# A change to a kernel

A Trainium2 kernel in Tile. Each change is traced through the code before it is run; then its result is given, and at the end why.

## The inputs

From the reference program:

~~~python
D_MODEL = 1024
BATCH = 1
SEQ = 1024
DEPTH = 1
D_MIX = D_MODEL
D_POOL = D_MIX // 2
D_LRU = D_MIX - D_POOL
POOL_WINDOWS = (2, 4, 8, 16)
N_POOL_GROUPS = len(POOL_WINDOWS)
POOL_GROUP_WIDTH = D_POOL // N_POOL_GROUPS
LRU_HEADS = 8
LRU_BLOCK = D_LRU // LRU_HEADS
CONV_WIDTH = 4
LRU_C = 8.0
D_FF = 4 * D_MODEL
PLE_DIM = 256
RMS_EPS = 1e-6
D_IN_PROJ = D_POOL + D_LRU + D_LRU
MIX_WIDTH = D_MODEL
ATTN_WIDTH = MIX_WIDTH // 2
SSM_WIDTH = MIX_WIDTH - ATTN_WIDTH
HEAD_DIM = 64
N_HEADS = ATTN_WIDTH // HEAD_DIM
DILATED_BRANCHES = ((128, 1), (512, 4), (2048, 16))
BLOCK = 128
SSM_GROUP = 16
N_SSM_GROUPS = SSM_WIDTH // SSM_GROUP
STATE_DIM = 64
D_FF_2 = 2816
IN_WIDTH = 3 * ATTN_WIDTH + SSM_WIDTH
NORM_EPS = 1e-6
DT_MIN = 1e-3
DT_MAX = 1e-1
_drawn_inputs = setup_inputs
def setup_inputs(seed=0):
    out = dict(first_inputs(seed))
    for name, value in second_inputs(seed + 1).items():
        if name != "x":
            out[name + "_2"] = value
    return out
def setup_inputs(seed=0):
    import zlib
    import numpy as np
    out = dict(_drawn_inputs(seed))
    spreads = {}
    factors = {'pool_b': 5.984,
     'conv_b': 5.14,
     'gate_a_b': 62.697,
     'gate_x_b': 43.799,
     'norm_ple_g': 8.0,
     'b_ple_gate': 64.0,
     'a_re_2': 200.0,
     'b_glu_2': 25.201,
     'ffn2_post_g_2': 3.535,
     'a_im_2': 35.368,
     'log_dt_2': 42.384,
     'b_re_2': 48.152,
     'b_im_2': 49.736,
     'c_re_2': 48.632,
     'c_im_2': 49.256}
    for name, (base, spread) in spreads.items():
        noise = np.random.default_rng([zlib.crc32(name.encode()), seed]).standard_normal(out[name].shape)
        drawn = base * np.exp(spread * noise) if base else spread * noise
        out[name] = __import__('jax').numpy.asarray(drawn.astype(out[name].dtype))
    for name, factor in factors.items():
        out[name] = (out[name] * factor).astype(out[name].dtype)
    return out
~~~

## The kernel

This version passes the check below. Parts that the changes do not touch are left out, as marked.

~~~python
from contextlib import ExitStack
import numpy as np
import concourse.bass as bass
import concourse.bacc as bacc
import concourse.tile as tile
from concourse import mybir
from concourse.bass_utils import run_bass_kernel_spmd
from concourse.masks import make_identity
F32 = mybir.dt.float32
F32R = mybir.dt.float32r
I32 = mybir.dt.int32
AF = mybir.ActivationFunctionType
ALU = mybir.AluOpType
PSUM = bass.MemoryType.PSUM
DRAM = bass.MemoryType.DRAM
P = 128
S = 1024
D = 1024
NT = S // P
H = 512
EPS = 1e-6
WINDOWS = (2, 4, 8, 16)
NEG = -1.0e30
NW = 5
NF = 22
LN2_HI, LN2_LO = 0.693359375, -2.12194440e-4
MAGIC = 12582912.0
VECS = (("norm_mix_g", 8), ("norm_mlp_g", 8), ("norm_ple_g", 8), ("ffn1_pre_g_2", 8), ("mix_pre_g_2", 8),
        ("ffn2_pre_g_2", 8), ("pool_b", 4), ("pool_scale", 4), ("conv_w", 16), ("conv_b", 4),
        ("gate_a_b", 4), ("gate_x_b", 4), ("lru_L", 4), ("b_glu_2", 4))
COL = {}
for _name, _n in VECS:
    COL[_name] = sum(COL_N for _, COL_N in VECS[: len(COL)])
NVEC = sum(n for _, n in VECS)
def up_pieces(w, starts):
    k = w.shape[0] // P
    return np.stack([w[:, c : c + P].reshape(k, P, P).transpose(1, 0, 2).reshape(P, k * P) for c in starts])
def half_pieces(w, c0):
    return np.stack([w[r : r + 256, c0 : c0 + H].reshape(2, P, H).transpose(1, 0, 2).reshape(P, 2 * H)
                     for r in range(0, w.shape[0], 256)])
def row_pieces(w):
    return w.reshape(-1, P, D)
def layout(a):
    a = {k: np.asarray(v) for k, v in a.items()}
    z = {}
    z["x"] = a["x"].reshape(S, D)
    z["vecs"] = np.concatenate([a[n].reshape(k, P) for n, k in VECS])
    z["rows"] = np.stack([a[n].reshape(D) for n in ("b_ple_gate", "norm_final_g", "ffn1_post_g_2", "mix_post_g_2",
                                                    "ffn2_post_g_2")])
    z["w_in"] = up_pieces(a["w_in"][0], range(0, 1536, P))
    z["w_out"] = row_pieces(a["w_out"][0])
    bd = np.zeros((P, 2, 4, P), np.float32)
    for n, name in enumerate(("gate_a_w", "gate_x_w")):
        for h in range(8):
            o = (h % 2) * 64
            bd[o : o + 64, n, h // 2, o : o + 64] = a[name][0, h]
    z["gates"] = bd.reshape(P, D)
    z["pool_w"] = a["pool_w"][0].transpose(1, 0, 2).reshape(P, H)
    z["w_up"] = up_pieces(a["w_up"][0], range(0, 4096, P))
    z["w_down"] = row_pieces(a["w_down"][0])
    z["pT"] = np.ascontiguousarray(a["p"][0, 0].T)
    z["w_proj"] = np.concatenate([half_pieces(a["w_ple_proj"][0], c) for c in (0, H)])
    z["w_gate"] = np.concatenate([half_pieces(a["w_ple_gate"][0], c) for c in (0, H)])
    for n in (1, 2):
        z["f%d_in" % n] = up_pieces(a["ffn%d_w_in_2" % n][0], range(0, 5632, P))
        z["f%d_out" % n] = row_pieces(a["ffn%d_w_out_2" % n][0])
    w = a["w_mix_in_2"][0]
    z["w_qk"] = up_pieces(w, [o + P * j for j in range(4) for o in (0, 512)])
    z["w_u"] = half_pieces(w, 1536)
    z["w_v"] = half_pieces(w, 1024)
    z["w_glu"] = up_pieces(a["w_glu_2"][0], range(0, 512, P))
    z["w_mo"] = row_pieces(a["w_mix_out_2"][0])
    dup = lambda v: np.concatenate([v, v], 0)
    z["s5a"] = np.concatenate([dup(a["a_re_2"][0].T), dup(a["a_im_2"][0].T),
                               np.broadcast_to(a["log_dt_2"][0], (P, 32))], 1)
    gp = lambda n, order: a[n][0].transpose(order).reshape(64, 512)
    br, bi = gp("b_re_2", (1, 0, 2)), gp("b_im_2", (1, 0, 2))
    cr, ci = gp("c_re_2", (2, 0, 1)), gp("c_im_2", (2, 0, 1))
    z["s5w"] = np.stack([np.concatenate([np.concatenate(v, 0) for v in w], 1)
                         for w in (((br, bi), (bi, br)), ((cr, ci), (ci, cr)))])
    z["s5d"] = np.ascontiguousarray(a["d_skip_2"][0].reshape(32, 16).T)
    dist = np.arange(P)[:, None] + 896 - np.arange(1024)[None, :]
    cnt = (dist <= 128) * 1 + ((dist % 4 == 0) & (dist <= 512)) * 1 + (dist % 16 == 0) * 1
    cnt = np.where(dist >= 0, cnt, 0)
    lnc = np.where(cnt > 0, np.log(np.maximum(cnt, 1)), NEG)
    z["bias"] = np.stack([-(2.0 ** -(h + 1)) * dist + lnc for h in range(8)]).astype(np.float32)
    return z
class Model:
    def __init__(self, ctx, tc, a, out):
        self.tc, self.nc, self.a, self.out = tc, tc.nc, a, out
        pool = lambda n, b, **k: ctx.enter_context(tc.tile_pool(name=n, bufs=b, **k))
        self.pc = pool("c", 1)
        self.pu = pool("u", 24)
        self.pw = pool("w", NW)
        self.pr = pool("r", 4)
        self.pt = pool("t", 5)
        self.psm = pool("sm", 8)
        self.pd = pool("d", 1, space=DRAM)
        self.ps = pool("ps", 8, space=PSUM)
    def u(self, name, dt=F32, shape=None, tag="u"):
        n = {"u": 24, "x": 8, "s": 4, "g": 1}[tag]
        return self.pu.tile(shape or [P, D], dt, name=name, tag=tag, bufs=n)
    def tmp(self, name, shape=None, dt=F32):
        return self.pt.tile(shape or [P, H], dt, name=name, tag="t")
    def sm(self, name, n=1):
        return self.psm.tile([P, n], F32, name=name, tag="s%d" % n, bufs=8 if n < 16 else 1)
    def bank(self, name="b"):
        return self.ps.tile([P, H], F32, name=name, tag="b")
    def consts(self):
        nc, a = self.nc, self.a
        self.idn = self.pc.tile([P, P], F32, name="idn")
        make_identity(nc, self.idn)
        self.mh = self.pc.tile([P, 1], F32, name="mh")
        nc.vector.memset(self.mh, -0.5)
        raw = self.tmp("vraw", [NVEC, P])
        nc.sync.dma_start(out=raw, in_=a["vecs"])
        pp = self.bank()
        nc.tensor.transpose(pp[:, :NVEC], raw, self.idn[:NVEC, :NVEC])
        self.cv = self.pc.tile([P, NVEC], F32, name="cv")
        nc.vector.tensor_copy(self.cv, pp[:, :NVEC])
    def c(self, name, k=0):
        j = COL[name] + k
        return self.cv[:, j : j + 1]
    def raw(self, src, shape=None, name="raw"):
        r = self.pr.tile([P] + (shape or [D]), F32, name=name, tag="raw")
        self.nc.sync.dma_start(out=r, in_=src)
        return r
    def plan(self):
        a = self.a
        q = []
        def add(name, which, k=None):
            for j in which:
                q.append((a[name][j], k))
        add("w_in", (4, 5, 8, 9, 6, 7, 10, 11, 2, 3, 0, 1), 8)
        add("w_out", (4, 5, 6, 7, 2, 3, 0, 1))
        for j in range(17):
            if j < 16:
                add("w_up", (2 * j, 2 * j + 1), 8)
            if j > 0:
                add("w_down", (2 * j - 2, 2 * j - 1))
        for n in range(2):
            add("w_proj", (n,), 2)
            add("w_gate", range(4 * n, 4 * n + 4), 2)
        def ffn(n):
            for j in range(NF // 2):
                for f in (2 * j, 2 * j + 1):
                    add("f%d_in" % n, (f, NF + f), 8)
                if 0 < j < NF // 2 - 1:
                    add("f%d_out" % n, (2 * j - 2, 2 * j - 1))
            add("f%d_out" % n, range(NF - 4, NF))
        ffn(1)
        add("w_qk", (0, 1), 8)
        add("w_u", range(4), 2)
        add("w_qk", range(2, 8), 8)
        add("w_v", range(4), 2)
        add("w_glu", range(4), 4)
        add("w_mo", (4, 5, 6, 7, 0, 1, 2, 3))
        ffn(2)
        self.queue, self.ahead, self.at = q, [], 0
    def fetch(self, src, k):
        nc = self.nc
        n = src.shape[-1]
        r = self.raw(src, [n])
        shape = [P, k, n // k] if k else [P, n]
        h = self.pw.tile(shape, F32R, name="wh", tag="wh")
        l = self.pw.tile(shape, F32R, name="wl", tag="wl")
        if k:
            r = r.rearrange("p (k f) -> p k f", k=k)
        nc.scalar.activation(h, r, AF.Copy)
        nc.gpsimd.tensor_tensor(l, r, h.bitcast(F32), op=ALU.subtract)
        return h, l
    def prefetch(self, n):
        while self.at < len(self.queue) and len(self.ahead) < n:
            self.ahead.append(self.fetch(*self.queue[self.at]))
            self.at += 1
    def take(self, m):
        self.prefetch(m)
        r, self.ahead = self.ahead[:m], self.ahead[m:]
        self.prefetch(NW - m)
        return r
    def rstd(self, src):
        nc = self.nc
        ss = self.sm("ss")
        junk = self.tmp("junk", [P, D], mybir.dt.bfloat16)
        nc.scalar.activation(junk, src, AF.Square, accum_out=ss)
        v = self.sm("v")
        nc.vector.tensor_scalar(out=v, in0=ss, scalar1=1.0 / D, scalar2=EPS, op0=ALU.mult, op1=ALU.add)
        r = self.sm("r")
        nc.gpsimd.tensor_tensor(r, v, self.mh, op=ALU.pow)
        return r
    def norm(self, src):
        nc = self.nc
        ss = self.sm("ss")
        xs = self.u("xs", tag="s")
        nc.scalar.activation(xs, src, AF.Square, accum_out=ss)
        v = self.sm("v")
        nc.vector.tensor_scalar(out=v, in0=ss, scalar1=1.0 / D, scalar2=EPS, op0=ALU.mult, op1=ALU.add)
        r = self.sm("r")
        nc.gpsimd.tensor_tensor(r, v, self.mh, op=ALU.pow)
        nc.vector.tensor_scalar(out=xs, in0=src, scalar1=r, scalar2=None, op0=ALU.mult)
        return xs
    def new_z(self, whole=False):
        if whole:
            f = [[self.u("zf", F32R) for _ in range(8)] for _ in range(2)]
            return lambda m, k, sl: f[m][k][:, sl]
        h = [[], []]
        def get(m, k, sl):
            n = sl.start // H
            if not h[n]:
                h[n] += [self.u("z", F32R, [P, 2, H]) for _ in range(8)]
            return h[n][k][:, m, slice(sl.start - n * H, sl.stop - n * H, sl.step)]
        return get
    def z_half(self, z, half, xs, gain):
        nc = self.nc
        sl = slice(half * H, half * H + H)
        for k in range(8):
            pp = self.bank()
            for q in range(4):
                nc.tensor.transpose(pp[:, q * P : (q + 1) * P], xs[q][:, k * P : (k + 1) * P], self.idn)
            g = self.c(gain, k)
            zh = z(0, k, sl)
            nc.scalar.activation(zh, pp, AF.Copy, scale=g)
            nc.vector.scalar_tensor_tensor(out=z(1, k, sl), in0=pp, scalar=g, in1=zh.bitcast(F32),
                                           op0=ALU.mult, op1=ALU.subtract)
    def norm_all(self, X, gain):
        z = self.new_z()
        for half in range(2):
            self.z_half(z, half, [self.norm(X[half * 4 + q]) for q in range(4)], gain)
        return z
    def ups(self, pieces, z, first=False):
        nc = self.nc
        nk = pieces[0][0].shape[1]
        def mm(pp, w, m, k, n, st, sp):
            nc.tensor.matmul(pp[n], w[:, k, :], z(m, k, slice(n * H, n * H + H)), start=st, stop=sp)
        if first:
            res = [[None, None] for _ in pieces]
            for n in range(2):
                for r, (wh, wl) in zip(res, pieces):
                    r[n] = self.bank()
                    for k in range(nk):
                        mm(r, wh, 0, k, n, k == 0, False)
                        mm(r, wh, 1, k, n, False, False)
                        mm(r, wl, 0, k, n, False, k == nk - 1)
            return res
        res = []
        for wh, wl in pieces:
            pp = [self.bank(), self.bank()]
            for k in range(nk):
                for n in range(2):
                    mm(pp, wh, 0, k, n, k == 0, False)
                for n in range(2):
                    mm(pp, wh, 1, k, n, False, False)
                for n in range(2):
                    mm(pp, wl, 0, k, n, False, k == nk - 1)
            res.append(pp)
        return res
    def down(self, hs, ws, X, init=False, done=None):
        nc = self.nc
        nf = len(hs)
        for t in range(NT):
            pp = [self.bank(), self.bank()]
            ts = slice(t * P, (t + 1) * P)
            for f in range(nf):
                hh, hl = hs[f]
                wh, wl = ws[f]
                for w in (wh, wl):
                    for n in range(2):
                        nc.tensor.matmul(pp[n], hh[:, ts], w[:, n * H : (n + 1) * H],
                                         start=f == 0 and w is wh, stop=False)
                for n in range(2):
                    nc.tensor.matmul(pp[n], hl[:, ts], wh[:, n * H : (n + 1) * H],
                                     start=False, stop=f == nf - 1)
            for n in range(2):
                sl = slice(n * H, n * H + H)
                if init:
                    nc.scalar.activation(X[t][:, sl], pp[n], AF.Copy)
                else:
                    nc.vector.tensor_tensor(X[t][:, sl], pp[n], X[t][:, sl], op=ALU.add)
            if done:
                done(t)
    def pool_in(self, g, pp):
        nc = self.nc
        w = WINDOWS[g]
        u = self.u("pu", tag="s")
        for n in range(2):
            nc.scalar.activation(u[:, n * H : (n + 1) * H], pp[n], AF.Copy)
        s, sh = u, 1
        while sh < w:
# ... lines 289 to 293 left out
        nc.vector.scalar_tensor_tensor(out=d[:, w - 1 :], in0=s[:, w - 1 :], scalar=1.0 / w,
                                       in1=u[:, w - 1 :], op0=ALU.mult, op1=ALU.subtract)
        e = self.sm("pe", 16)
        nc.vector.tensor_tensor(e[:, : w - 1], s[:, : w - 1], self.cnt[:, : w - 1], op=ALU.mult)
        nc.vector.tensor_tensor(d[:, : w - 1], e[:, : w - 1], u[:, : w - 1], op=ALU.subtract)
        return d
    def pool_out(self, g, d):
        nc = self.nc
        hi, lo = self.u("yh", F32R), self.u("yl", F32R)
        for n in range(2):
            sl = slice(n * H, n * H + H)
            q = self.bank()
            nc.tensor.matmul(q, self.pw_sb[:, g, :], d[:, sl], start=True, stop=True)
            y = self.tmp("py")
            nc.vector.tensor_scalar(out=y, in0=q, scalar1=self.c("pool_b", g), scalar2=self.c("pool_scale", g),
                                    op0=ALU.add, op1=ALU.mult)
            nc.scalar.activation(hi[:, sl], y, AF.Copy)
            nc.vector.tensor_tensor(lo[:, sl], y, hi.bitcast(F32)[:, sl], op=ALU.subtract)
        return hi, lo
    def lru_in(self, j, pp, pg):
        nc = self.nc
        u, xb = self.u("lu", tag="x"), self.u("xb", tag="s")
        for n in range(2):
            sl = slice(n * H, n * H + H)
            nc.scalar.activation(u[:, sl], pp[n], AF.Copy)
        nc.vector.tensor_scalar(out=xb, in0=u, scalar1=self.c("conv_w", 12 + j), scalar2=self.c("conv_b", j),
                                op0=ALU.mult, op1=ALU.add)
# ... lines 321 to 328 left out
    def lru_gates(self, st):
        nc = self.nc
        for s in st:
            j, xb = s["j"], s["xb"]
            r, i = s["r"], s["i"] = self.u("lr"), self.u("li")
            for n in range(2):
                sl = slice(n * H, n * H + H)
                for wt, bias, o in ((self.bda, "gate_a_b", r), (self.bdx, "gate_x_b", i)):
                    q = self.bank()
                    nc.tensor.matmul(q, wt[:, j, :], xb[:, sl], start=True, stop=True)
                    nc.scalar.activation(o[:, sl], q, AF.Sigmoid, bias=self.c(bias, j))
    def lru_out(self, st):
        nc = self.nc
        for s in st:
# ... lines 343 to 345 left out
            nc.scalar.activation(th, r, AF.Tanh, scale=self.nc8[:, j : j + 1])
            nc.gpsimd.tensor_tensor(s["i"], s["i"], s["xb"], op=ALU.mult)
            nc.vector.tensor_tensor(r, av, av, op=ALU.mult)
            nc.vector.scalar_tensor_tensor(out=th, in0=r, scalar=1.0, in1=th, op0=ALU.add, op1=ALU.mult)
# ... lines 350 to 352 left out
        for s in st:
# ... lines 354 to 357 left out
            nc.vector.tensor_tensor(th, th, s["gl"], op=ALU.mult)
            res.append(self.hilo(th))
        return res
    def mix_consts(self):
# ... lines 362 to 367 left out
        self.cnt = self.pc.tile([P, 16], F32, name="cnt")
        for t in range(15):
            nc.gpsimd.memset(self.cnt[:, t : t + 1], 1.0 / (t + 1))
        L = self.cv[:, COL["lru_L"] : COL["lru_L"] + 4]
        t = [self.pc.tile([P, 4], F32, name="ls%d" % k) for k in range(5)]
# ... lines 373 to 384 left out
        self.c8 = self.pc.tile([P, 4], F32, name="c8")
        self.nc8 = self.pc.tile([P, 4], F32, name="nc8")
        nc.vector.scalar_tensor_tensor(out=self.c8, in0=t[3], scalar=-16.0, in1=t[4], op0=ALU.mult, op1=ALU.add)
        nc.vector.tensor_scalar(out=self.nc8, in0=self.c8, scalar1=-1.0, scalar2=None, op0=ALU.mult)
    def mixer1(self):
        nc, a = self.nc, self.a
        X = [self.u("X", tag="x") for _ in range(NT)]
        for t in range(NT):
            nc.sync.dma_start(out=X[t], in_=a["x"][t * P : (t + 1) * P, :])
            if t == 3:
                self.prefetch(2)
        z = self.new_z()
        for half in range(2):
            self.z_half(z, half, [self.norm(X[half * 4 + q]) for q in range(4)], "norm_mix_g")
        y = {}
        st = []
        for jj in range(2):
            ul = self.ups(self.take(2), z, first=jj == 0)
            if jj == 0:
                self.mix_consts()
            else:
                self.lru_gates(st)
            ug = self.ups(self.take(2), z)
            st = [self.lru_in(2 * jj + f, ul[f], ug[f]) for f in range(2)]
            if jj == 0:
                st0 = st
            else:
                y[4], y[5] = self.lru_out(st0)
        u1 = [self.pool_in(2 + f, pp) for f, pp in enumerate(self.ups(self.take(2), z))]
        self.lru_gates(st)
        u0 = [self.pool_in(f, pp) for f, pp in enumerate(self.ups(self.take(2), z))]
        y[6], y[7] = self.lru_out(st)
        X = [self.u("X", tag="x") for _ in range(NT)]
        self.down([y[4], y[5]], self.take(2), X, init=True)
        y[3], y[2] = self.pool_out(3, u1[1]), self.pool_out(2, u1[0])
        y[1], y[0] = self.pool_out(1, u0[1]), self.pool_out(0, u0[0])
        for k in (6, 2):
            self.down([y[k], y[k + 1]], self.take(2), X)
        def residual(t):
            r = self.raw(a["x"][t * P : (t + 1) * P, :], name="xr")
            nc.gpsimd.tensor_tensor(X[t], X[t], r, op=ALU.add)
        self.down([y[0], y[1]], self.take(2), X, done=residual)
        return X
    def relu2(self, pp):
        nc = self.nc
        hh, hl = self.u("hh", F32R), self.u("hl", F32R)
        for n in range(2):
            sl = slice(n * H, n * H + H)
            r = self.tmp("r")
            nc.scalar.activation(r, pp[n], AF.Relu)
            nc.vector.tensor_tensor(r, r, r, op=ALU.mult)
            nc.scalar.activation(hh[:, sl], r, AF.Copy)
            nc.vector.tensor_tensor(hl[:, sl], r, hh.bitcast(F32)[:, sl], op=ALU.subtract)
        return hh, hl
    def mlp(self, X, aside={}):
        z = self.norm_all(X, "norm_mlp_g")
        prev = None
        for j in range(16):
            ups = self.ups(self.take(2), z, first=j == 0)
            hs = [self.relu2(pp) for pp in ups]
            if prev:
                self.down(prev, self.take(2), X)
            if j in aside:
                aside[j]()
            prev = hs
        self.down(prev, self.take(2), X)
    def ple(self, X, done=None):
        nc, a = self.nc, self.a
        pth = [self.u("pth", F32R) for _ in range(2)]
        ptl = [self.u("ptl", F32R) for _ in range(2)]
        for k in range(2):
            pt = self.raw(a["pT"][k * P : (k + 1) * P, :])
            nc.scalar.activation(pth[k], pt, AF.Copy)
            nc.gpsimd.tensor_tensor(ptl[k], pt, pth[k].bitcast(F32), op=ALU.subtract)
        gb = self.bcast(a["rows"][0], "bple")
        for n in range(2):
            (wh, wl), = self.take(1)
            pj = []
            for t in range(NT):
                ts = slice(t * P, (t + 1) * P)
                pp = self.bank()
                for k in range(2):
                    nc.tensor.matmul(pp, pth[k][:, ts], wh[:, k, :], start=k == 0, stop=False)
                    nc.tensor.matmul(pp, pth[k][:, ts], wl[:, k, :], start=False, stop=False)
                    nc.tensor.matmul(pp, ptl[k][:, ts], wh[:, k, :], start=False, stop=k == 1)
                if t % 2 == 0:
                    pj2 = self.u("pj", shape=[P, 2, H])
                nc.scalar.activation(pj2[:, t % 2, :], pp, AF.Copy)
                pj.append(pj2[:, t % 2, :])
            if n == 0:
                z = self.norm_all(X, "norm_ple_g")
            ws = self.take(4)
            sl = slice(n * H, n * H + H)
            for t in range(NT):
                ts = slice(t * P, (t + 1) * P)
                pp = self.bank()
                self.tokmm(pp, z, ts, ws)
                s = self.tmp("sg")
                nc.vector.tensor_tensor(s, pp, gb[:, sl], op=ALU.add)
                nc.scalar.activation(s, s, AF.Sigmoid)
                nc.gpsimd.tensor_tensor(s, s, pj[t], op=ALU.mult)
                nc.vector.tensor_tensor(X[t][:, sl], X[t][:, sl], s, op=ALU.add)
                if n == 1 and done:
                    done(t)
    def tokmm(self, pp, z, ts, ws):
        nc = self.nc
        for k in range(8):
            wh, wl = ws[k // 2]
            zh, zl = z(0, k, ts), z(1, k, ts)
            nc.tensor.matmul(pp, zh, wh[:, k % 2, :], start=k == 0, stop=False)
            nc.tensor.matmul(pp, zh, wl[:, k % 2, :], start=False, stop=False)
            nc.tensor.matmul(pp, zl, wh[:, k % 2, :], start=False, stop=k == 7)
    def bcast(self, v, name):
        t = self.u(name, tag="g")
        self.nc.sync.dma_start(out=t, in_=v.partition_broadcast(P))
        return t
    def spill(self, name):
        return [self.pd.tile([P, D], F32, name="%s%d" % (name, t), tag="%s%d" % (name, t)) for t in range(NT)]
    def enter2(self, X):
        nc = self.nc
        self.xd = self.spill("xa")
        gf, xs = [], []
        z = self.new_z()
        def done(t):
            if t == 0:
                gf.append(self.raw(self.a["rows"][1].partition_broadcast(P), name="gfin"))
            r = self.rstd(X[t])
            nc.vector.scalar_tensor_tensor(out=X[t], in0=X[t], scalar=r, in1=gf[0], op0=ALU.mult, op1=ALU.mult)
            nc.sync.dma_start(out=self.xd[t], in_=X[t])
            xs.append(self.norm(X[t]))
            if t % 4 == 3:
                self.z_half(z, t // 4, xs[t - 3 : t + 1], "ffn1_pre_g_2")
        return done, z
    def residual(self, Y, t, G, xin, xout):
        nc = self.nc
        x = self.raw(xin[t], name="xr")
        r = self.rstd(Y[t])
        nc.vector.scalar_tensor_tensor(out=Y[t], in0=Y[t], scalar=r, in1=G, op0=ALU.mult, op1=ALU.mult)
        nc.vector.tensor_tensor(x, x, Y[t], op=ALU.add)
        nc.sync.dma_start(out=xout[t], in_=x)
        return x
    def swiglu(self, pg, pu):
        nc = self.nc
        hh, hl = self.u("hh", F32R), self.u("hl", F32R)
        for n in range(2):
            sl = slice(n * H, n * H + H)
            s = self.tmp("sw")
            nc.scalar.activation(s, pg[n], AF.Silu)
            nc.vector.tensor_tensor(s, s, pu[n], op=ALU.mult)
            nc.scalar.activation(hh[:, sl], s, AF.Copy)
            nc.vector.tensor_tensor(hl[:, sl], s, hh.bitcast(F32)[:, sl], op=ALU.subtract)
        return hh, hl
    def ffn(self, z, done):
        Y = [self.u("Y", tag="x") for _ in range(NT)]
        prev = []
        nj = NF // 2
        for j in range(nj):
            hs = []
            for f in range(2):
                pg, pu = self.ups(self.take(2), z, first=j == 0)
                hs.append(self.swiglu(pg, pu))
            if 0 < j < nj - 1:
                self.down(prev, self.take(2), Y, init=j == 1)
                prev = []
            prev += hs
        self.down(prev, self.take(4), Y, done=lambda t: done(Y, t))
    def half_scale(self, row, name):
        g = self.bcast(self.a["rows"][row], name)
        self.nc.scalar.activation(g, g, AF.Copy, scale=0.5)
        return g
    def exp_acc(self, x, n, nw):
        v = self.nc.vector
        T = lambda k: self.sv[:, n + k * nw : n + (k + 1) * nw]
# ... lines 558 to 560 left out
        v.tensor_scalar(out=a, in0=a, scalar1=MAGIC, scalar2=None, op0=ALU.add)
        v.tensor_scalar(out=a, in0=a, scalar1=MAGIC, scalar2=None, op0=ALU.subtract)
        v.scalar_tensor_tensor(out=r, in0=a, scalar=-LN2_HI, in1=r, op0=ALU.mult, op1=ALU.add)
        v.scalar_tensor_tensor(out=r, in0=a, scalar=-LN2_LO, in1=r, op0=ALU.mult, op1=ALU.add)
# ... lines 565 to 572 left out
        v.tensor_tensor(s2, p, s1, op=ALU.add)
        v.tensor_scalar(out=s1, in0=s1, scalar1=1.0, scalar2=None, op0=ALU.subtract)
        v.tensor_tensor(p, p, s1, op=ALU.add)
        return p, s2
    def s5_small(self):
# ... lines 578 to 581 left out
        par = self.psm.tile([P, 96], F32, name="s5a", tag="s5a", bufs=1)
        nc.sync.dma_start(out=par, in_=a["s5a"])
        are, aim, ldt = par[:, 0:32], par[:, 32:64], par[:, 64:96]
        small = lambda name, n=32: self.psm.tile([P, n], F32, name=name, tag=name, bufs=1)
        _, dt = self.exp_acc(ldt, 0, 32)
# ... lines 587 to 599 left out
        v.tensor_scalar(out=n, in0=n, scalar1=MAGIC, scalar2=None, op0=ALU.add)
        v.tensor_scalar(out=n, in0=n, scalar1=MAGIC, scalar2=None, op0=ALU.subtract)
        left = 2 * np.pi
        for bits in (5, 13, 21, None):
            c = left if bits is None else np.floor(left * 2.0 ** bits) / 2.0 ** bits
            left -= c
            v.scalar_tensor_tensor(out=ang, in0=n, scalar=-float(c), in1=ang, op0=ALU.mult, op1=ALU.add)
# ... lines 607 to 628 left out
        for d in range(1, 8):
            o, q = slice(32 * d + 32, 32 * d + 64), slice(32 * d, 32 * d + 32)
            v.tensor_tensor(t1, pr[:, q], pr[:, 32:64], op=ALU.mult)
            v.tensor_tensor(t2, pi[:, q], pi[:, 32:64], op=ALU.mult)
            v.tensor_tensor(pr[:, o], t1, t2, op=ALU.subtract)
            v.tensor_tensor(t1, pr[:, q], pi[:, 32:64], op=ALU.mult)
            v.tensor_tensor(t2, pi[:, q], pr[:, 32:64], op=ALU.mult)
            v.tensor_tensor(pi[:, o], t1, t2, op=ALU.add)
        fr, fi, den = cm1, cs, sv2[:, 960:992]
        v.tensor_tensor(t1, are, are, op=ALU.mult)
# ... lines 639 to 641 left out
        v.tensor_tensor(t1, nr, are, op=ALU.mult)
# ... lines 643 to 645 left out
        v.tensor_tensor(t1, ni, are, op=ALU.mult)
# ... lines 647 to 666 left out
        self.sxy = self.pd.tile([P, 4, 512], F32, name="sxy", tag="sxy")
        nc.sync.dma_start(out=self.sxy[:, 0:2, :], in_=xb)
        nc.sync.dma_start(out=self.sxy[:, 2:4, :], in_=xc)
        self.sd = [self.pd.tile([4, P, D], F32, name="s5_%d" % e, tag="s5_%d" % e) for e in range(8)]
        dsk = self.psm.tile([16, 32], F32, name="dsk", tag="dsk", bufs=1)
        nc.sync.dma_start(out=dsk, in_=a["s5d"])
        self.dsk = dsk
    def s5_eighth(self, e):
# ... lines 675 to 677 left out
        xy = self.psm.tile([P, 4, 64], F32, name="xy", tag="xy", bufs=1)
# ... lines 679 to 681 left out
        def power(t, d0):
            t = t.rearrange("p (d g) -> p g d", g=32)[:, gs, d0 : d0 + 8]
            return t.unsqueeze(3).broadcast_to([P, 4, 8, 16])
        f4 = lambda t: t.rearrange("p (g d c) -> p g d c", g=4, c=16)
        def combine(t, p0, a, b, op):
            x = self.tmp("s5e")
            nc.vector.tensor_tensor(f4(t), over(a), power(self.pwr, p0), op=ALU.mult)
            nc.gpsimd.tensor_tensor(f4(x), over(b), power(self.pwi, p0), op=ALU.mult)
            nc.vector.tensor_tensor(t, t, x, op=op)
# ... lines 691 to 693 left out
        pp = self.bank()
# ... lines 695 to 707 left out
        pp = self.bank()
# ... lines 709 to 738 left out
        nc.sync.dma_start(out=dr[3], in_=cs.rearrange("p a g c -> p (a g c)"))
    def s5_u(self, z, ws):
        nc = self.nc
        self.ut = [self.u("ut", shape=[P, 8, 8, 16]) for _ in range(4)]
# ... lines 743 to 752 left out
    def s5_main(self, e, Y):
        nc = self.nc
        L = []
# ... lines 756 to 762 left out
        B, C, MU, T = L
        U = MU[:, 1, :]
        ut = self.ut[e // 2].rearrange("p g d c -> p (g d c)")
        w = self.u("s5t", shape=[P, 2, H])
        pp = self.bank()
# ... lines 768 to 782 left out
        G = B.rearrange("p a (g c) -> p a g c", g=4)
# ... lines 784 to 787 left out
        pp = self.bank()
# ... lines 789 to 796 left out
    def s5_out(self, Y):
        nc = self.nc
        yt = self.u("yt")
        y3 = yt.rearrange("p (c t) -> p t c", t=8)
        for n in range(2):
            pp = self.bank()
            for k in range(4):
                nc.tensor.transpose(pp[:, k * P : (k + 1) * P],
                                    Y[:, 4 * n + k].rearrange("p g c -> p (g c)"), self.idn)
            nc.vector.tensor_copy(y3[:, 4 * n : 4 * n + 4, :], pp.rearrange("p (t c) -> p t c", t=4))
        return yt
    def hilo(self, t, tag="u"):
        hi, lo = self.u("hi", F32R, tag=tag), self.u("lo", F32R, tag=tag)
        self.nc.scalar.activation(hi, t, AF.Copy)
        self.nc.gpsimd.tensor_tensor(lo, t, hi.bitcast(F32), op=ALU.subtract)
        return hi, lo
    def glu(self, ys):
        nc = self.nc
        self.ssm = [self.pd.tile([P, S], F32, name="ssm%d" % k, tag="ssm%d" % k) for k in range(4)]
        y2 = [self.hilo(y) for y in ys]
        z = lambda m, k, sl: y2[k][m][:, sl]
        for j in range(2):
            ups = self.ups(self.take(2), z)
            for f in range(2):
# ... lines 821 to 826 left out
                nc.sync.dma_start(out=self.ssm[k], in_=ys[k])
    def qk(self, z, pieces, tag, first=False):
        nc = self.nc
        res = []
        for pp, scale in zip(self.ups(pieces, z, first=first), (0.125, 1.0)):
            t = self.u("qk", tag=tag)
            for n in range(2):
                nc.scalar.activation(t[:, n * H : n * H + H], pp[n], AF.Copy, scale=scale)
            res.append(t)
        return res
    def v_proj(self, z, ws):
        nc = self.nc
        self.V = []
        for t in range(NT):
            pp = self.bank()
            self.tokmm(pp, z, slice(t * P, (t + 1) * P), ws)
            if t % 2 == 0:
                v2 = self.u("v", tag="x", shape=[P, 2, 8, 64])
                self.V.append(v2)
            nc.scalar.activation(v2[:, t % 2], pp.rearrange("p (h e) -> p h e", h=8), AF.Copy)
    def heads_in(self, q, k):
        nc = self.nc
        kl = self.u("kl", F32R)
        res = []
        for a in range(2):
            me, other = slice(64 * a, 64 * a + 64), slice(64 - 64 * a, 128 - 64 * a)
            qq, kd = self.u("qq", F32R), self.u("kd", F32R)
            nc.scalar.activation(qq[me], q[me], AF.Copy)
            nc.scalar.activation(kd[me], k[me], AF.Copy)
            nc.scalar.activation(kd[other], k[me], AF.Copy)
            nc.gpsimd.tensor_tensor(qq[other], q[me], qq.bitcast(F32)[me], op=ALU.subtract)
            nc.gpsimd.tensor_tensor(kl[me], k[me], kd.bitcast(F32)[me], op=ALU.subtract)
            res.append((qq, kd, kl[me], me))
        return res
    def softmax(self, ops, bias, half):
        nc = self.nc
        qq, kd, kl, me = ops
        if half:
            ps = [self.u("P") for _ in range(4)]
        else:
            two = [self.u("P", shape=[P, 2, H]) for _ in range(2)]
            ps = [two[c // 2][:, c % 2] for c in range(4)]
        mx, den = self.sm("mx", 8), self.sm("den", 4)
        for c, p in enumerate(ps):
            qb = 4 * half + c
            w = (qb + 1) * P
            o = 896 - qb * P
            cuts = [0, w] if w <= H else ([0, 384, w] if w < 896 else [0, H, w])
            init = -3.0e38
            for n, (k0, k1) in enumerate(zip(cuts, cuts[1:])):
                pp = self.bank()[:, : k1 - k0]
                qs = slice(qb * P, (qb + 1) * P)
                nc.tensor.matmul(pp, qq[:, qs], kd[:, k0:k1], start=True, stop=False)
                nc.tensor.matmul(pp, qq[me, qs], kl[:, k0:k1], start=False, stop=True)
                m = mx[:, c : c + 1] if n == len(cuts) - 2 else mx[:, 4 + c : 5 + c]
                nc.vector.tensor_tensor_reduce(out=p[:, k0:k1], in0=pp, in1=bias[:, o + k0 : o + k1], scale=1.0,
                                               scalar=init, op0=ALU.add, op1=ALU.max, accum_out=m)
                init = m
            nc.vector.tensor_scalar(out=mx[:, c : c + 1], in0=mx[:, c : c + 1], scalar1=-1.0, scalar2=None,
                                    op0=ALU.mult)
# ... lines 887 to 889 left out
        return ps
    def values(self, h, ps, half, at):
        nc = self.nc
        po = self.bank("po")
        me = slice(64 * (h % 2), 64 * (h % 2) + 64)
        last = 4 * half + 3
        for kt in range(last + 1):
            c0 = max(0, kt - 4 * half)
            sl = slice(c0 * P, H)
            pp = self.bank()
            for c in range(c0, 4):
                nc.tensor.transpose(pp[:, c * P : (c + 1) * P], ps[c][:, kt * P : (kt + 1) * P], self.idn)
            pt = self.tmp("pt")
            if kt % 2:
                nc.vector.tensor_copy(pt[:, sl], pp[:, sl])
            else:
                nc.scalar.activation(pt[:, sl], pp[:, sl], AF.Copy)
            nc.tensor.matmul(po[me, sl], self.V[kt // 2][:, kt % 2, h, :], pt[:, sl], start=kt == 0, stop=kt == last)
        nc.scalar.activation(at[me, half * H : half * H + H], po[me], AF.Copy)
    def attention(self, qk):
        at, late = [], []
        ops = [self.heads_in(*qk[0])]
        for j in range(4):
            at.append(self.u("at"))
            for a in range(2):
                h = 2 * j + a
                bias = self.raw(self.a["bias"][h], name="bias")
                if a == 0 and j < 3:
                    ops.append(self.heads_in(*qk[j + 1]))
                for half in range(2):
                    ps = self.softmax(ops[j][a], bias, half)
                    late.append((h, ps, half, at[j]))
                    if len(late) > 2:
                        self.values(*late.pop(0))
# ... lines 924 to 926 left out
    def mixer2(self, z, done, dbg=False):
        nc = self.nc
        qk = [self.qk(z, self.take(2), "s", first=True)]
        self.s5_u(z, self.take(4))
        ys = []
        for q in range(4):
            Y = self.u("s5y", shape=[P, 8, 8, 16])
            for e in (2 * q, 2 * q + 1):
                self.s5_main(e, Y)
            ys.append(self.s5_out(Y))
            if q == 1:
                qk.append(self.qk(z, self.take(2), "s"))
        for j in range(2):
            qk.append(self.qk(z, self.take(2), "x"))
        self.v_proj(z, self.take(4))
        self.glu(ys)
        at = self.attention(qk)
        parts = [self.hilo(self.raw(y)) for y in self.ssm] + at
        if dbg:
            for n, (hi, lo) in enumerate(parts[4:] + parts[:4]):
                t = self.u("dbg")
                nc.vector.tensor_tensor(t, hi.bitcast(F32), lo.bitcast(F32), op=ALU.add)
                nc.sync.dma_start(out=self.out[n * P : (n + 1) * P, :], in_=t)
            return
        Y = [self.u("Y", tag="x") for _ in range(NT)]
        for j in range(4):
            self.down(parts[2 * j : 2 * j + 2], self.take(2), Y, init=j == 0,
                      done=(lambda t: done(Y, t)) if j == 3 else None)
    def seam(self, G, xin, xout, gain, whole=False):
        xs = []
        z = self.new_z(whole) if gain else None
        def done(Y, t):
            x = self.residual(Y, t, G, xin, xout)
            if gain:
                xs.append(self.norm(x))
                if t % 4 == 3:
                    self.z_half(z, t // 4, xs[t - 3 : t + 1], gain)
        return done, z
    def block2(self, z, upto):
        x0, x1, x2 = self.xd, self.spill("xb"), self.spill("xc")
        rows = lambda: [self.out[t * P : (t + 1) * P, :] for t in range(NT)]
        G = self.half_scale(2, "g1")
        last = upto == "f1"
        done, z2 = self.seam(G, x0, rows() if last else x1, None if last else "mix_pre_g_2", True)
        self.ffn(z, done)
        if last:
            return
        if upto == "as":
            return self.mixer2(z2, None, True)
        G = self.bcast(self.a["rows"][3], "g2")
        last = upto == "mix2"
        done, z = self.seam(G, x1, rows() if last else x2, None if last else "ffn2_pre_g_2")
        self.mixer2(z2, done)
        if last:
            return
        G = self.half_scale(4, "g3")
        self.ffn(z, self.seam(G, x2, rows(), None)[0])
    def dump(self, X):
        for t in range(NT):
            self.nc.sync.dma_start(out=self.out[t * P : (t + 1) * P, :], in_=X[t])
def build(tc, a, out, upto="all", skip=False):
    with ExitStack() as ctx:
        m = Model(ctx, tc, a, out)
        m.consts()
        m.plan()
        X = m.mixer1()
        if upto == "mix1":
            return m.dump(X)
        aside = {e + 3: (lambda e=e: m.s5_eighth(e)) for e in range(8)}
        aside[1] = m.s5_small
        m.mlp(X, aside)
        if upto == "mlp":
            return m.dump(X)
        if upto == "ple":
            m.ple(X)
            return m.dump(X)
        done, z = m.enter2(X)
        m.ple(X, done)
        m.block2(z, upto)
def kernel(**inputs):
    arrays = {"in_" + k: np.ascontiguousarray(v) for k, v in layout(inputs).items()}
    nc = bacc.Bacc("TRN2", target_bir_lowering=False, num_devices=1, dynamic_dma_scratch_size=1024)
    a = {k[3:]: nc.dram_tensor(k, v.shape, F32, kind="ExternalInput").ap() for k, v in arrays.items()}
    out = nc.dram_tensor("out", (1, S, D), F32, kind="ExternalOutput").ap()
    with tile.TileContext(nc) as tc:
        build(tc, a, out[0])
    r = run_bass_kernel_spmd(nc, [arrays], core_ids=[0])
    return r.results[0]["out"]
~~~

## The check

Each version is built for the chip and then run in the instruction-level simulator with its race detector on. The run must end, and the outputs must be finite and agree with the reference within bounds. A version can fail by a data race, a semaphore race, a deadlock, NaN or inf, wrong values, a read of memory that it has not written, or a refusal by the build. The simulator fills memory that was never written with NaN and refuses most reads of bytes that still belong to an earlier tile. Tile gives a tile its slot at its first write; tiles of one tag take their slots in the order in which the code first writes them, while other ready work may be reordered; a deadlock over slots is found when the kernel is built.

## Change 1, to the kernel above

~~~diff
--- before.py
+++ after.py
@@ -133,11 +133,11 @@
                 q.append((a[name][j], k))
         add("w_in", (4, 5, 8, 9, 6, 7, 10, 11, 2, 3, 0, 1), 8)
         add("w_out", (4, 5, 6, 7, 2, 3, 0, 1))
-        for j in range(17):
-            if j < 16:
-                add("w_up", (2 * j, 2 * j + 1), 8)
-            if j > 0:
+        for j in range(16):
+            add("w_up", (2 * j, 2 * j + 1), 8)
+            if 0 < j < 15:
                 add("w_down", (2 * j - 2, 2 * j - 1))
+        add("w_down", range(28, 32))
         for n in range(2):
             add("w_proj", (n,), 2)
             add("w_gate", range(4 * n, 4 * n + 4), 2)
@@ -222,11 +222,16 @@
             nc.scalar.activation(zh, pp, AF.Copy, scale=g)
             nc.vector.scalar_tensor_tensor(out=z(1, k, sl), in0=pp, scalar=g, in1=zh.bitcast(F32),
                                            op0=ALU.mult, op1=ALU.subtract)
-    def norm_all(self, X, gain):
+    def follow(self, X, gain, before=None):
+        xs = []
         z = self.new_z()
-        for half in range(2):
-            self.z_half(z, half, [self.norm(X[half * 4 + q]) for q in range(4)], gain)
-        return z
+        def done(t):
+            if before:
+                before(X, t)
+            xs.append(self.norm(X[t]))
+            if t % 4 == 3:
+                self.z_half(z, t // 4, xs[t - 3 : t + 1], gain)
+        return done, z
     def ups(self, pieces, z, first=False):
         nc = self.nc
         nk = pieces[0][0].shape[1]
@@ -418,13 +423,13 @@
         self.down([y[4], y[5]], self.take(2), X, init=True)
         y[3], y[2] = self.pool_out(3, u1[1]), self.pool_out(2, u1[0])
         y[1], y[0] = self.pool_out(1, u0[1]), self.pool_out(0, u0[0])
-        for k in (6, 2):
-            self.down([y[k], y[k + 1]], self.take(2), X)
-        def residual(t):
+        self.down([y[6], y[7]], self.take(2), X)
+        def residual(X, t):
             r = self.raw(a["x"][t * P : (t + 1) * P, :], name="xr")
             nc.gpsimd.tensor_tensor(X[t], X[t], r, op=ALU.add)
-        self.down([y[0], y[1]], self.take(2), X, done=residual)
-        return X
+        done, z = self.follow(X, "norm_mlp_g", residual)
+        self.down([y[k] for k in (2, 3, 0, 1)], self.take(4), X, done=done)
+        return X, z
     def relu2(self, pp):
         nc = self.nc
         hh, hl = self.u("hh", F32R), self.u("hl", F32R)
@@ -436,49 +441,50 @@
             nc.scalar.activation(hh[:, sl], r, AF.Copy)
             nc.vector.tensor_tensor(hl[:, sl], r, hh.bitcast(F32)[:, sl], op=ALU.subtract)
         return hh, hl
-    def mlp(self, X, aside={}):
-        z = self.norm_all(X, "norm_mlp_g")
-        prev = None
+    def mlp(self, X, z, aside={}):
+        prev = []
         for j in range(16):
             ups = self.ups(self.take(2), z, first=j == 0)
             hs = [self.relu2(pp) for pp in ups]
-            if prev:
+            if 0 < j < 15:
                 self.down(prev, self.take(2), X)
+                prev = []
             if j in aside:
                 aside[j]()
-            prev = hs
-        self.down(prev, self.take(2), X)
-    def ple(self, X, done=None):
+            prev += hs
+        self.ple_in()
+        done, z = self.follow(X, "norm_ple_g")
+        self.down(prev, self.take(4), X, done=done)
+        return z
+    def ple_in(self):
+        nc = self.nc
+        self.pt_ = []
+        for k in range(2):
+            hi, lo = self.u("pth", F32R), self.u("ptl", F32R)
+            pt = self.raw(self.a["pT"][k * P : (k + 1) * P, :])
+            nc.scalar.activation(hi, pt, AF.Copy)
+            nc.gpsimd.tensor_tensor(lo, pt, hi.bitcast(F32), op=ALU.subtract)
+            self.pt_.append((hi, lo))
+    def ple(self, X, z, done=None):
         nc, a = self.nc, self.a
-        pth = [self.u("pth", F32R) for _ in range(2)]
-        ptl = [self.u("ptl", F32R) for _ in range(2)]
-        for k in range(2):
-            pt = self.raw(a["pT"][k * P : (k + 1) * P, :])
-            nc.scalar.activation(pth[k], pt, AF.Copy)
-            nc.gpsimd.tensor_tensor(ptl[k], pt, pth[k].bitcast(F32), op=ALU.subtract)
         gb = self.bcast(a["rows"][0], "bple")
         for n in range(2):
+            sl = slice(n * H, n * H + H)
             (wh, wl), = self.take(1)
             pj = []
             for t in range(NT):
                 ts = slice(t * P, (t + 1) * P)
                 pp = self.bank()
-                for k in range(2):
-                    nc.tensor.matmul(pp, pth[k][:, ts], wh[:, k, :], start=k == 0, stop=False)
-                    nc.tensor.matmul(pp, pth[k][:, ts], wl[:, k, :], start=False, stop=False)
-                    nc.tensor.matmul(pp, ptl[k][:, ts], wh[:, k, :], start=False, stop=k == 1)
+                for k, (hi, lo) in enumerate(self.pt_):
+                    nc.tensor.matmul(pp, hi[:, ts], wh[:, k, :], start=k == 0, stop=False)
+                    nc.tensor.matmul(pp, hi[:, ts], wl[:, k, :], start=False, stop=False)
+                    nc.tensor.matmul(pp, lo[:, ts], wh[:, k, :], start=False, stop=k == 1)
                 if t % 2 == 0:
                     pj2 = self.u("pj", shape=[P, 2, H])
                 nc.scalar.activation(pj2[:, t % 2, :], pp, AF.Copy)
                 pj.append(pj2[:, t % 2, :])
-            if n == 0:
-                z = self.norm_all(X, "norm_ple_g")
             ws = self.take(4)
-            sl = slice(n * H, n * H + H)
-            for t in range(NT):
-                ts = slice(t * P, (t + 1) * P)
-                pp = self.bank()
-                self.tokmm(pp, z, ts, ws)
+            def gate(t, pp):
                 s = self.tmp("sg")
                 nc.vector.tensor_tensor(s, pp, gb[:, sl], op=ALU.add)
                 nc.scalar.activation(s, s, AF.Sigmoid)
@@ -486,9 +492,21 @@
                 nc.vector.tensor_tensor(X[t][:, sl], X[t][:, sl], s, op=ALU.add)
                 if n == 1 and done:
                     done(t)
-    def tokmm(self, pp, z, ts, ws):
-        nc = self.nc
-        for k in range(8):
+            tile_at = lambda t: slice(t * P, (t + 1) * P)
+            for t in range(4 if n == 0 else NT):
+                pp = self.bank()
+                self.tokmm(pp, z, tile_at(t), ws)
+                gate(t, pp)
+            if n == 0:
+                pp = [self.bank() for _ in range(4)]
+                for m in range(4):
+                    for t in range(4):
+                        self.tokmm(pp[t], z, tile_at(4 + t), ws, range(2 * m, 2 * m + 2))
+                for t in range(4):
+                    gate(4 + t, pp[t])
+    def tokmm(self, pp, z, ts, ws, ks=range(8)):
+        nc = self.nc
+        for k in ks:
             wh, wl = ws[k // 2]
             zh, zl = z(0, k, ts), z(1, k, ts)
             nc.tensor.matmul(pp, zh, wh[:, k % 2, :], start=k == 0, stop=False)
@@ -520,7 +538,7 @@
         x = self.raw(xin[t], name="xr")
         r = self.rstd(Y[t])
         nc.vector.scalar_tensor_tensor(out=Y[t], in0=Y[t], scalar=r, in1=G, op0=ALU.mult, op1=ALU.mult)
-        nc.vector.tensor_tensor(x, x, Y[t], op=ALU.add)
+        nc.gpsimd.tensor_tensor(x, x, Y[t], op=ALU.add)
         nc.sync.dma_start(out=xout[t], in_=x)
         return x
     def swiglu(self, pg, pu):
@@ -949,9 +967,9 @@
                 nc.sync.dma_start(out=self.out[n * P : (n + 1) * P, :], in_=t)
             return
         Y = [self.u("Y", tag="x") for _ in range(NT)]
-        for j in range(4):
-            self.down(parts[2 * j : 2 * j + 2], self.take(2), Y, init=j == 0,
-                      done=(lambda t: done(Y, t)) if j == 3 else None)
+        for j in range(2):
+            self.down(parts[2 * j : 2 * j + 2], self.take(2), Y, init=j == 0)
+        self.down(parts[4:], self.take(4), Y, done=lambda t: done(Y, t))
     def seam(self, G, xin, xout, gain, whole=False):
         xs = []
         z = self.new_z(whole) if gain else None
@@ -989,20 +1007,20 @@
         m = Model(ctx, tc, a, out)
         m.consts()
         m.plan()
-        X = m.mixer1()
+        X, z = m.mixer1()
         if upto == "mix1":
             return m.dump(X)
         aside = {e + 3: (lambda e=e: m.s5_eighth(e)) for e in range(8)}
         aside[1] = m.s5_small
-        m.mlp(X, aside)
+        z = m.mlp(X, z, aside)
         if upto == "mlp":
             return m.dump(X)
         if upto == "ple":
-            m.ple(X)
+            m.ple(X, z)
             return m.dump(X)
-        done, z = m.enter2(X)
-        m.ple(X, done)
-        m.block2(z, upto)
+        done, z2 = m.enter2(X)
+        m.ple(X, z, done)
+        m.block2(z2, upto)
 def kernel(**inputs):
     arrays = {"in_" + k: np.ascontiguousarray(v) for k, v in layout(inputs).items()}
     nc = bacc.Bacc("TRN2", target_bir_lowering=False, num_devices=1, dynamic_dma_scratch_size=1024)
~~~

### Trace

1. The diff in order.
- `plan`: the `w_up` and `w_down` loop is rewritten, with the last four `w_down` pieces added after it.
- `follow` replaces `norm_all`: tag "s" (4 slots), tag "u" (24 slots) and banks are now used inside the `done` callback of `down`.
- `mixer1`: the last two `down` calls merge into one with `take(4)`, and z is returned.
- `mlp`: the last two `down` calls merge, `ple_in` runs before the last one, and z comes out for `ple`.
- `ple`: it uses `self.pt_`; for n=0 the tokens t=4..7 run in four interleaved banks; `tokmm` gains `ks`.
- `residual`: the add moves to gpsimd.
- `mixer2`: j=2,3 merge into one `down` with `take(4)`.
- `build`: passes z and z2.

2. Do the queue and the takes agree in `mlp`? The queue gives up(0,1), up(2,3), down(0,1), and so on. At j=14 it gives up(28,29), down(26,27). At j=15 it gives up(30,31) and no down, then down 28..31. The code at j=1 has `prev` = hidden 0,1 and takes down(0,1). At j=14, `prev` = 26,27. `prev = []` then `prev += hs` gives 28,29; j=15 skips the down and appends 30,31. The last `take(4)` receives 28,29,30,31, so each piece meets its hidden block.

3. The other takes. `w_out` is (4,5,6,7,2,3,0,1). The takes are 4,5 with y4,y5; 6,7 with y6,y7; then four with `for k in (2, 3, 0, 1)`, which is the same order. `w_mo` is (4,5,6,7,0,1,2,3): parts 0,1, then 2,3, then `parts[4:]` with 0..3. The old loop paired them the same way. The tail of `attention` is left out, but the old loop already indexed parts up to 7 as pairs.

4. Do the weight slots close a cycle? The limit is NW=5. After `take(2)`, three are ahead, so 2+3=5. `take(4)` fetches one more, whose slot comes from the first of the two previous weights. `prefetch(1)` takes the second one's slot. Those two are last read by the preceding `down` in `mixer1` and `mixer2`, and by `ups` at j=15 in `mlp`. All of these are emitted earlier and need nothing from the new fetches. In `ple`, `take(1)` finds `w_proj` 0 ahead and fetches four gates into the slots of w_down 28..31, freed by the finished down. `take(4)` then fetches `w_proj` 1 into the slot of `w_proj` 0, last read by the projection matmuls above it. No fetch waits on its own consumer.

5. Tag "u" in `mixer1`. At the last down, y2,y3,y0,y1 hold 8 tiles. `done(3)` writes 8 z tiles, giving 16, and `done(7)` writes 8 more, at most 24. The old z had its last read in the pool `ups`, and y4..y7 in earlier downs. It fits even if nothing of y is released.

6. Tag "u" at the end of `mlp`. At j=15: z 16, hidden of 14 is 4, hidden of 15 is 4, so 24. `ple_in` then wants 4: must it wait for something later? Only for the old z, whose last reader is `ups` at j=15, already emitted. Held then: 8 hidden + 4 pt = 12. `done(3)` adds 8, giving 20. `done(7)` adds 8, which would be 28. That suspicion needs the order of `down`: the matmuls of t=7 stand before `if done: done(t)`, so the 8 hidden tiles have had their last read and those matmuls need no new z tile. The count falls to 12+8=20 once they release.

7. Tag "u" in `ple`. pt 4 + z 16 + pj 4 = 24 in n=0. In n=1 the new pj tiles replace those consumed by the n=0 gates. z2 half 0 is wanted at `done(3)` of n=1: pt is past its last read (4 free), and `z(m, k, tile_at(t))` for t<4 reads only `h[0]`, so 8 tiles release after t=3's matmuls. Twelve are available for eight. Half 1 at t=7 comes after all readers of `h[1]` and pj. The call order keeps n=1 sequential, so this holds.

8. Tag "u" in `mixer2`. The last down holds 8 tiles of `parts[4:]`, and the seam's z adds 8 at t=3 and 8 at t=7: 24 at most. `parts[:4]` were read by the first two downs. The z2 of 16 whole tiles was last read by `v_proj`.

9. Tag "s". `follow` holds four `xs` for t=0..3. `z_half` reads them before `norm(X[4])` writes the fifth. In `mixer1` the pool tiles `pu` are last read in `pool_in`, ahead of the down. Line 289 to 293 of `pool_in` are left out, but d's visible reader, in `pool_out`, is also ahead of the down.

10. Banks. For n=0 the new code opens four: `pp = [self.bank() for _ in range(4)]`. First writes at m=0 go t=0,1,2,3, in order. With m=0, ks is 0,1, so `start=k == 0` fires once per bank; m=1,2 set neither; m=3 has ks 6,7 and stops at 7. Could one start clear another's bits? The Trainium skill, under PSUM, states that a first matmul clears only the bank it writes on the quadrants it touches; each tile is padded to a bank of its own. All 24 matmuls of a token sum correctly, and `ws[k // 2]` is `ws[m]`.

11. Banks in the callback. `z_half` takes 8 in turn, each released by ScalarE and VectorE reads. The t=4 matmuls come later in tag order; the transposes need xs of t=0..3, which need only the t<4 adds. No cycle arises.

12. Raw slots (4). `ple_in` reads pT through raw and releases it after hi and lo are written, which wait on step 6's old z only. The `xr` tiles in the `mixer1` callback release after the gpsimd add. `gf` stays held until t=7 of n=1, while no take occurs in that loop.

13. Values and ordering. `before(X, t)` adds the input before `norm(X[t])`, and both access X[t], so Tile orders them across engines. In `mlp`, `norm(X[t])` reads after both halves of X[t] are updated. The n=0 gates change X[t] later than that norm read, as the reference path before had it. `gate` closes over `sl`, `pj`, `n`, and is called within the same trip. `self.pt_` is set by `ple_in` inside `mlp`, before `ple`.

14. The gpsimd add `x, x, Y[t]`: all operands are fp32 in SBUF, legal for that engine, in place elementwise. `norm(x)` and the store follow by dependency. `follow` and `seam` call `new_z` without writing, so slots are not held early. No pool size changes.

15. Weighing: the riskiest access is the first write of z half 1 at the end of `mlp`, where 12+16 exceeds 24. It is closed by `done(t)` standing after the t=7 matmuls that free the hidden tiles. The left-out lines keep their text. No fault was found, so the forecast is that the version will pass.

Verdict before the run: it passes the check (chance of passing: 87 in 100).

### Result

The version passed the check.

## Why change 1 passed

A near version deadlocked:

~~~text
DeadlockException: Deadlock detected!
Tile g1_8632 (needed by I-8633, InstDMACopy from kernel.py::517) is waiting for a slot of tag 'g' of pool 'u' (bufs=1); all of that tag's slots are held by bple_7672.
Tile wh_7676 (needed by I-7678, InstActivation from kernel.py::169) is waiting for a slot of tag 'wh' (without tag= or offset=, a tile's tag is its name) of pool 'w' (bufs=5); all of that tag's slots are held by wh_6956, wh_7090, wh_7096, wh_7238, wh_7244.
[cut]
~~~

From that version to this one:

~~~diff
--- before.py
+++ after.py
@@ -461,5 +461,5 @@
         self.pt_ = []
         for k in range(2):
-            hi, lo = self.u("pth", F32R, tag="s"), self.u("ptl", F32R, tag="s")
+            hi, lo = self.u("pth", F32R), self.u("ptl", F32R)
             pt = self.raw(self.a["pT"][k * P : (k + 1) * P, :])
             nc.scalar.activation(hi, pt, AF.Copy)
~~~

The easiest place to break is where `ple_in` puts its four tiles. They are written before the last `down` of `mlp` and read by the projections of both trips in `ple`, while that `down`'s callback calls `self.norm(X[t])`, whose `xs` uses tag "s", with 4 slots.

In the near version the two `hi` and two `lo` tiles filled all four "s" slots. The first `xs` then waited for projections of trip n=1. Those stand after `ws = self.take(4)` and the n=0 gates, which need the z made from `xs`: a cycle. The printed part names knock-on waits. `wh_7676` is likely the first fetch in `ple`, with its five slots likely held by the last four `w_down` pieces and the first `w_proj`. The t=4 matmuls need banks that follow those of `z_half`, so the `down` could not finish. `g1` waits for `bple`, read by gates that never ran. The "s" wait is not in the printed part.

`hi, lo = self.u("pth", F32R), self.u("ptl", F32R)` uses tag "u", 24 slots. There 4 + 8 hidden + 8 z is 20 at t=3, and 4 + 16 is 20 once the hidden tiles are free. In `ple`, 4 + 16 + 4 is 24. The deciding rule, slots granted at first write in code order per tag, comes from the stated check.

The trace in hindsight. Steps 6 and 7 decided it: they place the four `ple_in` tiles in tag "u" and count 20 at most in the last `down`, then 24 in `ple`. Step 9 counts four `xs` in "s", which leaves no spare slot, but does not link this to the placement of `ple_in`; step 15 ranks z half 1 in "u" as riskiest, while the near run broke through "s". Step 9 rested partly on left-out lines of `pool_in`, and steps 3 and 8 on the left-out tail of `attention`. The result settles those slot and pairing doubts for the build and simulator, and the interleaved banks in `ple` for the simulator; a chip run is not run.

To carry over. When a change writes long-lived tiles ahead of a callback that allocates, count the slots of each tag over the tiles' whole life, and check that their last reader does not depend on a tile of the same tag that is still waiting.
